# A change to a kernel

A Trainium2 kernel in raw Bass. Each change is traced through the code before it is run; then its result is given, and at the end why.

## The inputs

From the reference program:

~~~python
D_MODEL = 1024
BATCH = 1
SEQ = 1024
DEPTH = 2
N_MIXERS = 2
N_CONV_LAYERS = (DEPTH + N_MIXERS - 1) // N_MIXERS
N_MLA_LAYERS = DEPTH // N_MIXERS
CONV_WIDTH = 3
N_HEADS = 8
Q_LORA_RANK = 384
KV_LORA_RANK = 256
QK_NOPE_DIM = 128
QK_ROPE_DIM = 64
QK_HEAD_DIM = QK_NOPE_DIM + QK_ROPE_DIM
V_HEAD_DIM = 128
LATENT_DIM = Q_LORA_RANK + KV_LORA_RANK + QK_ROPE_DIM
ROPE_THETA = 10000.0
Q_BLOCK = 128
N_GROUPS = 8
EXPERTS_PER_GROUP = 8
N_EXPERTS = N_GROUPS * EXPERTS_PER_GROUP
TOP_K = 2
D_FF_EXPERT = 384
MOE_BLOCK = 128
RMS_EPS = 1e-6
MAX_POS_OFFSET = 1024
kernel_name = 'hybrid_conv_mla_hier_moe_encoder'
_drawn_inputs = setup_inputs
def setup_inputs(seed: int = 0) -> dict:
    key = jax.random.key(seed)
    ks = iter(jax.random.split(key, 32))
    f32 = jnp.float32
    def w(shape, fan_in):
        return jax.random.normal(next(ks), shape, f32) * (fan_in ** -0.5)
    def gain(shape):
        return 1.0 + 0.02 * jax.random.normal(next(ks), shape, f32)
    x = jax.random.normal(next(ks), (BATCH, SEQ, D_MODEL), f32)
    offsets = jax.random.randint(next(ks), (BATCH, 1), 0, MAX_POS_OFFSET, dtype=jnp.int32)
    positions = offsets + jnp.arange(SEQ, dtype=jnp.int32)[None, :]
    nc, nm, L = N_CONV_LAYERS, N_MLA_LAYERS, DEPTH
    return {
        'x': x,
        'positions': positions,
        'conv_norm_w': gain((nc, D_MODEL)),
        'conv_w_in': w((nc, D_MODEL, 3 * D_MODEL), D_MODEL),
        'conv_k': w((nc, CONV_WIDTH, D_MODEL), CONV_WIDTH),
        'conv_w_out': w((nc, D_MODEL, D_MODEL), D_MODEL),
        'mla_norm_w': gain((nm, D_MODEL)),
        'mla_w_down': w((nm, D_MODEL, LATENT_DIM), D_MODEL),
        'mla_q_lat_norm': gain((nm, Q_LORA_RANK)),
        'mla_kv_lat_norm': gain((nm, KV_LORA_RANK)),
        'mla_w_q_up': w((nm, Q_LORA_RANK, N_HEADS * QK_HEAD_DIM), Q_LORA_RANK),
        'mla_w_kv_up': w((nm, KV_LORA_RANK, N_HEADS * (QK_NOPE_DIM + V_HEAD_DIM)), KV_LORA_RANK),
        'mla_q_head_norm': gain((nm, QK_HEAD_DIM)),
        'mla_k_head_norm': gain((nm, QK_HEAD_DIM)),
        'mla_w_out': w((nm, N_HEADS * V_HEAD_DIM, D_MODEL), N_HEADS * V_HEAD_DIM),
        'ffn_norm_w': gain((L, D_MODEL)),
        'router_w_group': w((L, D_MODEL, N_GROUPS), D_MODEL),
        'router_b_group': 0.01 * jax.random.normal(next(ks), (L, N_GROUPS), f32),
        'router_w_expert': w((L, D_MODEL, N_EXPERTS), D_MODEL),
        'router_b_expert': 0.01 * jax.random.normal(next(ks), (L, N_EXPERTS), f32),
        'exp_w_gate': w((L, N_EXPERTS, D_MODEL, D_FF_EXPERT), D_MODEL),
        'exp_w_up': w((L, N_EXPERTS, D_MODEL, D_FF_EXPERT), D_MODEL),
        'exp_w_down': w((L, N_EXPERTS, D_FF_EXPERT, D_MODEL), D_FF_EXPERT),
    }
def setup_inputs(seed=0):
    import zlib
    import numpy as np
    out = dict(_drawn_inputs(seed))
    spreads = {}
    factors = {'mla_norm_w': 8.0,
     'mla_q_lat_norm': 8.0,
     'mla_kv_lat_norm': 8.0,
     'mla_q_head_norm': 8.0,
     'mla_k_head_norm': 8.0,
     'router_b_group': 5.728,
     'router_b_expert': 4.174}
    for name, (base, spread) in spreads.items():
        noise = np.random.default_rng([zlib.crc32(name.encode()), seed]).standard_normal(out[name].shape)
        drawn = base * np.exp(spread * noise) if base else spread * noise
        out[name] = __import__('jax').numpy.asarray(drawn.astype(out[name].dtype))
    for name, factor in factors.items():
        out[name] = (out[name] * factor).astype(out[name].dtype)
    return out
~~~

## The kernel

This version passes the check below. Parts that the changes do not touch are left out, as marked.

~~~python
from contextlib import ExitStack
import numpy as np
import concourse.bass as bass
from concourse import mybir
F32 = mybir.dt.float32
I32 = mybir.dt.int32
BF16 = mybir.dt.bfloat16
F32R = mybir.dt.float32r
ALU = mybir.AluOpType
ACT = mybir.ActivationFunctionType
X = mybir.AxisListType.X
P = 128
D, S = 1024, 1024
KD = D // P
NT = S // P
EPS = 1e-6
BANK = 512
NE, NG, EG = 64, 8, 8
NL = NG + NE
FF = 384
KF = FF // P
RANKS = 64
MAXR = 2 * S // RANKS
NH, NOPE, ROPE, VD = 8, 128, 64, 128
QD = NOPE + ROPE
QL, KVL = 384, 256
LAT = QL + KVL + ROPE
KQ, KKV = QL // P, KVL // P
HIGH, LOW = 0, 1
PARTS = ((HIGH, HIGH), (HIGH, LOW), (LOW, HIGH))
Y_RING = 6
AHEAD, DOWN_AHEAD = 8, 8
GU_SLOTS, DOWN_SLOTS = 4, 2
def wait(eng, sem, value):
    if isinstance(value, int) and value <= 0:
        return
    eng.wait_ge(sem, value)
# ... lines 38 to 40 left out
    def at(self, base):
        self.base, self.n = base, 0
    def mark(self, ins):
        ins.then_inc(self.sem, 1)
        self.n += 1
    def sync(self, ins=None):
        if ins is not None:
            self.mark(ins)
        self.eng.wait_ge(self.sem, self.base + self.n)
class Core:
    def __init__(self, nc, ins, out, ctx):
        self.nc, self.ins, self.out = nc, ins, out
        def sb(name, shape, dt=F32):
            return ctx.enter_context(nc.sbuf_tensor(name, shape, dt))
# ... lines 55 to 61 left out
        self.turned = sb("turned", [P, 2, KD, P])
        self.logits = sb("logits", [P, NT, NL])
        self.w_router = sb("w_router", [P, KD, NL])
        self.ident = sb("ident", [P, P])
        self.before = sb("before", [P, P], BF16)
        self.ones = sb("ones", [P, P], BF16)
        self.rank_of_col = sb("rank_of_col", [P, 2, RANKS])
        self.row_plus_1 = sb("row_plus_1", [P, 1])
        self.from_last = sb("from_last", [P, EG])
        self.round_start = sb("round_start", [P, MAXR])
        self.upper_half = sb("upper_half", [P, 1])
# ... lines 73 to 79 left out
        self.xw = sb("xw", [P, 2, 4, 2])
        self.gather_idx = sb("gather_idx", [P, NE], I32)
        self.scatter_idx = sb("scatter_idx", [P, NE], I32)
# ... lines 83 to 92 stand in the diff
        self.coded = self.typed("coded", at, [P, 2, NT, 2, NE], BF16)
# ... lines 94 to 102 stand in the diff
        self.picked = sb("picked", [P, 3, NT, EG])
        self.bias = sb("bias", [P, NL])
        self.ps = ctx.enter_context(nc.psum_tensor("ps", [P, 8, BANK], F32))
        self.h_rows = nc.dram_tensor("h_rows", [S, D], F32, kind="Internal").ap()
        self.y_rows = nc.dram_tensor("y_rows", [2 * S, D], F32, kind="Internal").ap()
    def typed(self, name, at, shape, dt, place=None):
# ... lines 109 to 112 left out
        at = [0]
        place = self.arena[:, 0:self.arena_words] if place is None else place
        words = place.shape[1]
        def piece(*shape):
            n = int(np.prod(shape))
            a = place[:, at[0]:at[0] + n]
            at[0] += n
            assert at[0] <= words, (at[0], words)
            if len(shape) == 2:
                a = a.rearrange("p (a b) -> p a b", b=shape[1])
            elif len(shape) == 3:
                a = a.rearrange("p (a b c) -> p a b c", b=shape[1], c=shape[2])
            elif len(shape) == 4:
                a = a.rearrange("p (a b c d) -> p a b c d", b=shape[1], c=shape[2], d=shape[3])
            return a
        piece.at = at
        return piece
def bc(ap, axis, n):
    a = ap.unsqueeze(axis)
    shape = list(a.shape)
    shape[axis] = n
    return a.broadcast_to(shape)
# ... lines 135 to 144 left out
class Norm:
    def __init__(self, c, sems, which, route, banks, logit_bank=None, split=None):
# ... lines 147 to 149 left out
        def sems(name):
            return named(f"{name}_{which}")
# ... lines 152 to 154 left out
        self.rows_ready = sems("norm_rows_ready")
# ... lines 156 to 189 left out
        act.activation(row, xt, ACT.Copy, scale=c.rstd[:, t:t + 1]).then_inc(self.rows_ready, 1)
# ... lines 191 to 234 left out
    def dve_evacuate_split(self, dve, t):
        c = self.c
        cols = slice(t * P, (t + 1) * P)
# ... lines 238 to 242 left out
        for g in range(2):
            dve.wait_ge(self.high_ready, 2 * t + g + 1)
            for j in range(4):
                k = 4 * g + j
                ins = dve.scalar_tensor_tensor(out=self.split[:, 1, k, cols], in0=c.ps[:, self.banks[g], j * P:(j + 1) * P],
# ... lines 248 to 253 left out
        at = (t % 2) * P
# ... lines 255 to 260 left out
    def act_logits(self, act, t):
        c = self.c
        act.wait_ge(self.logits_ready, t + 1)
        act.wait_ge(self.rstd_ready, t + 1)
# ... lines 265 to 280 stand in the diff
                step.sync()
        def reduce(out, a, op, wait_=True):
            step.mark(dve.tensor_reduce(out, a, X, op))
            if wait_:
# ... lines 285 to 330 stand in the diff
        self.gate_up_loaded = [self.sems(f"gate_up_loaded{i}") for i in range(GU_SLOTS)]
        self.down_loaded = [self.sems(f"down_loaded{i}") for i in range(DOWN_SLOTS)]
        self.piece = c.carve()
# ... lines 334 to 348 left out
class OutProjection:
    def __init__(self, c, sems, norm, dram, yT, w_out, w_high, w_low, y_split, experts):
        self.experts = experts
        self.c, self.norm, self.dram, self.yT, self.y_split = c, norm, dram, yT, y_split
# ... lines 353 to 377 left out
    def low_w(self, eng, h):
        for q in range(2):
            eng.wait_ge(self.w_high_ready, 2 * h + q + 1)
            ks = slice(4 * q, 4 * q + 4)
            eng.tensor_tensor(self.w_low[:, h, ks, :], self.w_out[:, h, ks, :], self.w_high[:, h, ks, :],
                              ALU.subtract).then_inc(self.w_low_ready[h], 1)
    def act_program(self, act):
# ... lines 385 to 396 left out
        for t in range(NT + 1):
# ... lines 398 to 401 left out
            if t < NT:
                act.wait_ge(self.x_added, 2 * t + 2)
                self.norm.act_squares(act, t)
                self.norm.act_rows(act, t)
    def pool_program(self, pool):
        def low_y(t):
# ... lines 408 to 414 stand in the diff
                low_y(t + 2)
            self.norm.pool_rstd(pool, t)
    def dve_program(self, dve):
        c = self.c
        def add(t, h):
# ... lines 420 to 425 left out
        dve.memset(c.earlier[:, 0, :], 0.0).then_inc(self.earlier_cleared, 1)
        dve.wait_ge(self.earlier_cleared, 1)
# ... lines 428 to 443 stand in the diff
            n = 2 * t + h
            wait(pe, self.x_added, n - 3)
            bank = c.ps[:, n % 4, :]
# ... lines 447 to 472 left out
def load_router(eng, c, layer, sem):
    eng.dma_start(c.bias[:, 0:NG], c.ins["router_b_group"][layer].partition_broadcast(P)).then_inc(sem, 16)
    eng.dma_start(c.bias[:, NG:NL], c.ins["router_b_expert"][layer].partition_broadcast(P)).then_inc(sem, 16)
    eng.dma_start(c.w_router[:, :, 0:NG],
# ... lines 477 to 483 stand in the diff
    w_split = c.typed("w_split", 2 * KD * S, [P, 3, 2, KD, P], F32R)
    piece = c.carve(c.whole_arena[:, 2 * KD * S + 6 * KD * P:])
    w_raw = piece(2, KD, P)
# ... lines 487 to 492 left out
    piece = c.carve(c.rows[:, :, :].rearrange("p a d -> p (a d)"))
# ... lines 494 to 518 left out
    with nc.Block() as block:
        @block.sync
        def _(sp):
# ... lines 522 to 537 left out
            for layer in range(2):
                for half in range(2):
# ... lines 540 to 545 stand in the diff
# ... lines 546 to 705 left out
class LatentPlaces:
    LOW_AT, HIGH_AT, RING_AT, EARLY_AT = 7296, 7296 + KD * LAT, 7296 + 2 * KD * LAT, 23680
    def __init__(self, c, sems):
# ... lines 709 to 715 left out
        self.y_pair = (ring(c.arena[:, self.RING_AT:self.RING_AT + 4 * D]) + ring(hT[:, 4 * D:8 * D])
# ... lines 717 to 724 stand in the diff
# ... lines 725 to 731 left out
    def load_small(self, sp):
        c, ins, loaded = self.c, self.c.ins, self.small_loaded
        sp.dma_start(c.pos_i[:, :], ins["positions"][0].rearrange("(t p) -> p t", p=P)).then_inc(loaded, 16)
        sp.dma_start(self.lat_gain[:, 0:KQ], ins["mla_q_lat_norm"][0].rearrange("(k p) -> p k", p=P)).then_inc(loaded, 16)
        sp.dma_start(self.lat_gain[:, KQ:KQ + KKV],
                     ins["mla_kv_lat_norm"][0].rearrange("(k p) -> p k", p=P)).then_inc(loaded, 16)
# ... lines 738 to 745 stand in the diff
    def act_high(self, act):
        for k in range(KD):
            act.activation(self.w_high[:, k, :], self.w_lat[:, k, :], ACT.Copy,
# ... lines 749 to 755 left out
def moe_phase(c, layer, experts, places=None):
    nc, ins = c.nc, c.ins
    sems = Sems(nc, f"moe{layer}")
    piece, w_gate_up, w_down = experts.piece, experts.gate_up, experts.down
# ... lines 760 to 766 left out
    rank = piece(2, NT)
    gates = c.gates
# ... lines 769 to 774 stand in the diff
    y_pair = c.arena[:, 0:Y_RING * 2 * D].rearrange("p (r k d) -> p r k d", r=Y_RING, k=2)
    gather_idx, scatter_idx, col_idx, n_rounds = c.gather_idx, c.scatter_idx, c.col_idx, c.n_rounds
    cleared = sems("cleared")
    w_gate_up_loaded, w_down_loaded = experts.gate_up_loaded, experts.down_loaded
    route_step = sems("route_step")
# ... lines 780 to 782 left out
    onehot_ready = sems("onehot_ready")
    idx_products = sems("idx_products")
    idx_ready = sems("idx_ready")
# ... lines 786 to 791 left out
    y_stored = sems("y_stored")
# ... lines 793 to 796 left out
    gate_up_copied = sems("gate_up_copied")
# ... lines 798 to 810 left out
    def free(g):
        return done(g - 2)
# ... lines 813 to 819 left out
    with nc.Block() as block:
        @block.sync
        def _(sp):
# ... lines 823 to 846 left out
# ... lines 847 to 853 stand in the diff
            else:
                sp.wait_ge(y_stored, count * NE + AHEAD)
# ... lines 856 to 952 left out
        def _(dve):
# ... lines 954 to 957 left out
            def tt(out, a, b, op):
                step.sync(dve.tensor_tensor(out, a, b, op))
            def red(out, a, op):
# ... lines 961 to 970 stand in the diff
            dve.tensor_copy(n_rounds[:, :], t_[0][:, 1:2]).then_inc(rounds_ready, 1)
            def make_gates():
                group, first, second = (c.picked[:, i, :, :] for i in range(3))
# ... lines 974 to 985 left out
                for k in range(2):
# ... lines 987 to 993 stand in the diff
                dve.tensor_tensor(xT[:, slot, :, :, :].rearrange("p j h m -> p (j h) m"),
                                  c.ps[:, slot, :].rearrange("p (a m) -> p a m", m=RANKS),
                                  bc(c.xw[:, layer, :, :].rearrange("p j h -> p (j h)"), 2, RANKS),
                                  ALU.mult).then_inc(xT_ready, 1)
            def expert_h(g, slot):
                dve.wait_ge(silu_ready, g + done(0))
                dve.wait_ge(y_products, g + down_done(-2))
                turned = c.ps[:, 4 + slot, 0:FF].rearrange("p (j m) -> p j m", m=P)
                dve.tensor_tensor(hidden[:, slot, :, :], silu[:, slot, :, :], turned[:, :, RANKS:P],
                                  ALU.mult).then_inc(hidden_ready, 1)
# ... lines 1004 to 1030 stand in the diff
                    e = pair * 2
# ... lines 1032 to 1052 left out
        def _(pe):
# ... lines 1054 to 1065 stand in the diff
                pe.wait_ge(gather_done[slot], g * 8 + (16 - 8 * slot))
                pe.wait_ge(xT_ready, g + free(0))
# ... lines 1068 to 1089 left out
            def down(g, slot):
# ... lines 1091 to 1093 left out
                for j in range(KF):
                    for half in range(2):
                        last_ = pe.matmul(c.ps[half * RANKS:(half + 1) * RANKS, 6 + slot, :], hidden[:, slot, j, :],
                                          w_down[:, slot, j, half * BANK:(half + 1) * BANK],
# ... lines 1098 to 1109 stand in the diff
                    turn_x(g + 1, (n + 1) % 2)
                    down(g - 1, (n - 1) % 2)
                    turn_h(g, n % 2)
# ... lines 1113 to 1118 stand in the diff
                        expert(g0 + turn * GU_SLOTS + n, n)
# ... lines 1120 to 1127 left out
def attention_phase(c, experts, places):
    nc, ins = c.nc, c.ins
    sems = Sems(nc, "mla")
    piece = c.carve(c.whole_arena)
# ... lines 1132 to 1135 left out
    K_SETS = 3
    k_split = c.typed("k_split", heads_at, [P, 2, K_SETS, S], F32R)
    q_split = c.typed("q_split", heads_at + 2 * K_SETS * S, [P, 2, 2, S], F32R)
# ... lines 1139 to 1141 left out
    piece = c.carve(c.whole_arena[:, v_at + 4 * NT * VD + 4 * NT * P:])
    piece_t, rope_gain = places.piece_t, places.rope_gain
    lat_gain, qk_gain = places.lat_gain, places.qk_gain
    piece_r = c.carve(c.rows[:, 2:4, :].rearrange("p a d -> p (a d)"))
    k_rope = piece_t(NT, ROPE)
    cos_q = piece_t(NT, ROPE)
    sin_q = piece_t(NT, ROPE)
# ... lines 1149 to 1155 stand in the diff
    head_rstd = piece_t(2, 2)
# ... lines 1157 to 1184 left out
    oT = c.hT
# ... lines 1186 to 1191 stand in the diff
    sin_out = sems("sin_out")
# ... lines 1193 to 1209 left out
    raw_copied = sems("raw_copied")
    head_squares = sems("head_squares")
# ... lines 1212 to 1222 stand in the diff
    qkT_ready = sems("qkT_ready")
    qk_high_ready = sems("qk_high_ready")
# ... lines 1225 to 1227 left out
    exps = sems("exps")
# ... lines 1229 to 1236 left out
    norm = Norm(c, sems, 3, True, (5, 6), logit_bank=7)
# ... lines 1238 to 1250 left out
    TILES = NH * NT
    AHEAD_UP, AHEAD_TURN = NT + 1, NT
    with nc.Block() as block:
        @block.sync
        def _(sp):
            def load_head(h, slot):
# ... lines 1257 to 1260 left out
                sp.dma_start(w_kv[:, slot, :, :], w[:, :, bass.ds(h, 1), :].rearrange("p k a m -> p (k a) m")
# ... lines 1262 to 1267 stand in the diff
            with sp.Fori(1, NH // 2) as pair:
# ... lines 1269 to 1276 left out
        def _(pool):
# ... lines 1278 to 1285 left out
            def head_tile(p):
                h, i, slot = p // NT, p % NT, p % 2
                pool.wait_ge(head_var_ready, p + 1)
                pool.tensor_tensor(head_rstd[:, slot, :], head_var[:, slot, :], c.minus_half[:, 0:2],
                                   ALU.pow).then_inc(head_rstd_ready, 1)
                pool.wait_ge(raw_copied, p + 1)
# ... lines 1292 to 1297 stand in the diff
                                   head_rstd[:, slot, 1:2], None, ALU.mult).then_inc(rows_scaled, 1)
                if i == 0:
                    wait(pool, pair_products, 4 * (h - 1))
# ... lines 1301 to 1309 left out
        def _(act):
# ... lines 1311 to 1358 left out
            def exp(s):
                slot = s % 2
                act.wait_ge(bias_ready, s + 1)
                wait(act, probs_turned[1], s - 1)
                act.activation(probs[:, slot, :], c.ps[:, 2 * slot:2 * slot + 2, :].rearrange("p a b -> p (a b)"),
                               ACT.Exp, bias=minus_max[:, slot, :], scale=SCALE,
                               accum_out=row_sum[:, slot, :]).then_inc(exps, 1)
# ... lines 1366 to 1369 left out
            def high_probs(s):
                for g, used in enumerate((half_products, pair_products)):
                    act.wait_ge(probs_turned[g], s + 1)
                    wait(act, used, s // 2)
                    act.activation(probsT[:, HIGH, 4 * g:4 * g + 4, (s % 2) * P:(s % 2 + 1) * P],
                                   c.ps[:, PROB_BANKS[g], :].rearrange("p (a m) -> p a m", m=P),
                                   ACT.Copy).then_inc(p_high_ready[g], 1)
            def copy_out(q):
# ... lines 1378 to 1393 stand in the diff
            act.wait_ge(pair_products, 4 * NH)
            out_projection.act_program(act)
        @block.vector
        def _(dve):
# ... lines 1398 to 1486 left out
            def find_var(p):
# ... lines 1488 to 1490 left out
                dve.tensor_tensor(head_sum2[:, slot, :], head_sumsq[:, slot, :], k_rope_sumsq[:, p % NT, :],
                                  ALU.add).then_inc(head_step, 1)
                dve.wait_ge(head_step, p + 1)
                dve.tensor_scalar(head_var[:, slot, :], head_sum2[:, slot, :], 1.0 / QD, EPS,
# ... lines 1495 to 1528 stand in the diff
                dve.tensor_reduce(row_max[:, slot, :], c.ps[:, 2 * slot:2 * slot + 2, :].rearrange("p a b -> p (a b)"),
# ... lines 1530 to 1533 left out
            def low_probs(s, g):
                dve.wait_ge(p_high_ready[g], s + 1)
                out = slice((s % 2) * P, (s % 2 + 1) * P)
                dve.tensor_tensor(probsT[:, LOW, 4 * g:4 * g + 4, out],
                                  c.ps[:, PROB_BANKS[g], :].rearrange("p (a m) -> p a m", m=P),
                                  probsT[:, HIGH, 4 * g:4 * g + 4, out], ALU.subtract).then_inc(p_low_ready[g], 1)
            def invert(s):
                dve.wait_ge(exps, s + 1)
                dve.reciprocal(row_rec[:, s % 2, :], row_sum[:, s % 2, :]).then_inc(rec_ready, 1)
# ... lines 1543 to 1550 left out
# ... lines 1551 to 1574 stand in the diff
            def turn_latents(t):
                pe.wait_ge(lat_scaled, 3 * t + 3)
                for g, (k0, n) in enumerate(((0, KQ), (KQ, KKV))):
                    wait(pe, latT_ready, 2 * t + g - 1)
# ... lines 1579 to 1674 left out
            for s in range(TILES):
# ... lines 1676 to 1684 left out
                if s + AHEAD_TURN < TILES:
                    wait(pe, p_low_ready[0], s)
                    turn_qk(s + AHEAD_TURN, 5)
            turn_probs(TILES - 1, TILES)
# ... lines 1689 to 1694 stand in the diff
def build_trunk(nc, ins, out):
    with ExitStack() as ctx:
# ... lines 1697 to 1704 stand in the diff
# ... lines 1705 to 1721 left out
~~~

## The check

Each version is built for the chip and then run in the instruction-level simulator with its race detector on. The run must end, and the outputs must be finite and agree with the reference within bounds. A version can fail by a data race, a semaphore race, a deadlock, NaN or inf, wrong values, a read of memory that it has not written, or a refusal by the build. The simulator fills memory that was never written with NaN and refuses most reads of bytes that still belong to an earlier tile.

## Change 1, to the kernel above

~~~diff
--- before.py
+++ after.py
@@ -83,10 +83,11 @@
         self.col_idx = sb("col_idx", [P, 4, 1], I32)
         self.n_rounds = sb("n_rounds", [P, 1], I32)
         self.pos_i = sb("pos_i", [P, NT], I32)
+        self.attn_gain = sb("attn_gain", [P, KQ + KKV + 4])
         self.arena_words = 28300
         self.arena_at = -(-nc.sbuf_base // 32) * 32
         self.arena = sb("arena", [P, self.arena_words])
-        self.route_words = 2900
+        self.route_words = 3196
         piece = self.carve(self.arena[:, self.arena_words - self.route_words:])
         self.chosen = piece(2, NT, NE)
         at = self.arena_words - self.route_words + 2 * NT * NE
@@ -94,9 +95,9 @@
         self.both = self.typed("both", at + 2 * NT * NE, [P, NT, NE], BF16)
         self.earlier = self.typed("earlier", at + 2 * NT * NE + NT * NE // 2, [P, NT + 1, NE], BF16)
         piece(2 * NT * NE + NT * NE // 2 + (NT + 1) * NE // 2)
-        self.route_big = piece(3, NE)
-        self.route_small = piece(8, EG)
-        self.route_tiny = piece(8)
+        self.route_big = piece(2, 2, NE)
+        self.route_small = piece(8, 2, EG)
+        self.route_tiny = piece(8, 2)
         self.whole_arena = self.arena[:, :]
         self.arena_words -= self.route_words
         self.exps = sb("exps", [P, 2, NT, EG])
@@ -265,16 +266,18 @@
         at = (t % 2) * P
         act.activation(c.logits[:, t, :], c.ps[:, self.logit_bank, at:at + NL],
                        ACT.Copy, scale=c.rstd[:, t:t + 1]).then_inc(self.logits_copied, 1)
-    def dve_route(self, dve, t, part=None):
+    def dve_route(self, dve, t):
         c = self.c
         step = Chain(dve, self.route_step)
-        step.at(t * self.ROUTE_STEPS)
-        lg = c.logits[:, t, 0:NG]
-        le = c.logits[:, t, NG:NL].rearrange("p (g j) -> p g j", j=EG)
-        big = [c.route_big[:, i, :].rearrange("p (g j) -> p g j", j=EG) for i in range(3)]
-        small = [c.route_small[:, i, :] for i in range(8)]
-        tiny = [c.route_tiny[:, i:i + 1] for i in range(8)]
-        group, first, second = (c.picked[:, i, t, :] for i in range(3))
+        step.at(t // 2 * self.ROUTE_STEPS)
+        ts = slice(t, t + 2)
+        lg = c.logits[:, ts, 0:NG]
+        le = c.logits[:, ts, NG:NL].rearrange("p t (g j) -> p t g j", j=EG)
+        big = [c.route_big[:, i, :, :].rearrange("p t (g j) -> p t g j", j=EG) for i in range(2)]
+        small = [c.route_small[:, i, :, :] for i in range(8)]
+        tiny = [c.route_tiny[:, i, :] for i in range(8)]
+        group, first, second = (c.picked[:, i, ts, :] for i in range(3))
+        bias_g, bias_e = bc(c.bias[:, 0:NG], 1, 2), c.bias[:, NG:NL].rearrange("p (g j) -> p g j", j=EG)
         def tt(out, a, b, op, wait_=True):
             step.mark(dve.tensor_tensor(out, a, b, op))
             if wait_:
@@ -285,46 +288,43 @@
                 step.sync()
         def first_largest(out, values, s, m):
             reduce(m, values, ALU.max)
-            step.sync(dve.scalar_tensor_tensor(out=s, in0=values, scalar=m, in1=c.from_last[:, :],
-                                               op0=ALU.is_equal, op1=ALU.mult))
+            tt(s, values, bc(m, 2, EG), ALU.is_equal)
+            tt(s, s, bc(c.from_last[:, :], 1, 2), ALU.mult)
             reduce(m, s, ALU.max)
-            step.sync(dve.tensor_scalar(out, s, m, None, ALU.is_equal))
-        if part != 1:
-            dve.wait_ge(self.logits_copied, t + 1)
-            wait(dve, self.route_step, t * self.ROUTE_STEPS)
-            reduce(tiny[0], lg, ALU.max, False)
-            tt(small[0], lg, c.bias[:, 0:NG], ALU.add)
-            first_largest(group, small[0], small[1], tiny[1])
-            tt(big[0], le, bc(group, 2, EG), ALU.mult, False)
-            tt(big[1], bc(group, 2, EG), c.bias[:, NG:NL].rearrange("p (g j) -> p g j", j=EG), ALU.mult)
-            reduce(small[2], big[0].rearrange("p g j -> p j g"), ALU.add, False)
-            reduce(small[3], big[1].rearrange("p g j -> p j g"), ALU.add, False)
-            step.mark(dve.tensor_scalar(c.exps[:, 0, t, :], lg, tiny[0], None, ALU.subtract))
-            step.sync()
-            tt(small[4], small[2], small[3], ALU.add, False)
-            reduce(tiny[2], small[2], ALU.max)
-            step.mark(dve.tensor_scalar(c.exps[:, 1, t, :], small[2], tiny[2], None, ALU.subtract))
-            first_largest(first, small[4], small[5], tiny[3])
-            assert step.n == self.FIRST_STEPS, step.n
-            if part == 0:
-                return
-        step.n = self.FIRST_STEPS
+            tt(out, s, bc(m, 2, EG), ALU.is_equal)
+        dve.wait_ge(self.logits_copied, t + 2)
+        wait(dve, self.route_step, t // 2 * self.ROUTE_STEPS)
+        reduce(tiny[0], lg, ALU.max, False)
+        tt(small[0], lg, bias_g, ALU.add)
+        first_largest(group, small[0], small[1], tiny[1])
+        tt(big[0], le, bc(group, 3, EG), ALU.mult, False)
+        tt(big[1], bc(group, 3, EG), bc(bias_e, 1, 2), ALU.mult)
+        reduce(small[2], big[0].rearrange("p t g j -> p t j g"), ALU.add, False)
+        reduce(small[3], big[1].rearrange("p t g j -> p t j g"), ALU.add, False)
+        tt(c.exps[:, 0, ts, :], lg, bc(tiny[0], 2, EG), ALU.subtract)
+        tt(small[4], small[2], small[3], ALU.add, False)
+        reduce(tiny[2], small[2], ALU.max)
+        tt(c.exps[:, 1, ts, :], small[2], bc(tiny[2], 2, EG), ALU.subtract, False)
+        first_largest(first, small[4], small[5], tiny[3])
         step.sync(dve.scalar_tensor_tensor(out=small[6], in0=first, scalar=-1e30, in1=small[4],
                                            op0=ALU.mult, op1=ALU.add))
         first_largest(second, small[6], small[7], tiny[4])
         for k, pick in enumerate((first, second)):
-            tt(c.chosen[:, k, t, :].rearrange("p (g j) -> p g j", j=EG), bc(group, 2, EG), bc(pick, 1, NG),
+            tt(c.chosen[:, k, ts, :].rearrange("p t (g j) -> p t g j", j=EG), bc(group, 3, EG), bc(pick, 2, NG),
                ALU.mult, False)
         step.sync()
-        tt(c.both[:, t, :], c.chosen[:, 0, t, :], c.chosen[:, 1, t, :], ALU.add, False)
+        tt(c.both[:, ts, :], c.chosen[:, 0, ts, :], c.chosen[:, 1, ts, :], ALU.add, False)
         for k in range(2):
-            step.mark(dve.tensor_scalar(c.coded[:, k, t, 0, :], c.chosen[:, k, t, :], float(k * NT + t), None, ALU.mult))
-            step.mark(dve.tensor_scalar(c.coded[:, k, t, 1, :], c.chosen[:, k, t, :], c.row_plus_1[:, 0:1], None,
+            at = 2 * (k * NT + t)
+            tiles = c.round_start[:, at:at + 4].rearrange("p (t a) -> p t a", a=2)[:, :, 0]
+            tt(c.coded[:, k, ts, 0, :], c.chosen[:, k, ts, :], bc(tiles, 2, NE), ALU.mult, False)
+            step.mark(dve.tensor_scalar(c.coded[:, k, ts, 1, :], c.chosen[:, k, ts, :], c.row_plus_1[:, 0:1], None,
                                         ALU.mult))
         step.sync()
-        tt(c.earlier[:, t + 1, :], c.earlier[:, t, :], c.both[:, t, :], ALU.add)
+        for u in (t, t + 1):
+            tt(c.earlier[:, u + 1, :], c.earlier[:, u, :], c.both[:, u, :], ALU.add)
         assert step.n == self.ROUTE_STEPS, step.n
-    ROUTE_STEPS, FIRST_STEPS = 31, 18
+    ROUTE_STEPS = 35
 class ExpertWeights:
     def __init__(self, c, layer):
         self.sems = Sems(c.nc, f"weights{layer}")
@@ -408,7 +408,6 @@
             pool.wait_ge(self.y_high_ready, t)
             pool.tensor_tensor(self.y_split[:, t % 2, LOW], self.yT[:, :, t * P:(t + 1) * P],
                                self.y_split[:, t % 2, HIGH], ALU.subtract).then_inc(self.y_low_ready, 1)
-        self.low_w(pool, 1)
         low_y(1)
         for t in range(NT):
             if t + 2 < NT:
@@ -428,16 +427,16 @@
         for t in range(NT + 1):
             if t < NT:
                 add(t, 0)
+            if t == 0:
+                self.low_w(dve, 1)
             if t >= 1:
                 self.norm.dve_evacuate_x(dve, t - 1, 1)
             if t < NT:
                 add(t, 1)
                 self.norm.dve_evacuate_x(dve, t, 0)
                 self.norm.dve_var(dve, t)
-            if t == NT:
-                self.norm.dve_route(dve, t - 2, 1)
-            if t >= 1:
-                self.norm.dve_route(dve, t - 1, 0 if t == NT - 1 else None)
+            if t >= 2 and t % 2 == 0:
+                self.norm.dve_route(dve, t - 2)
     def pe_program(self, pe, y_ready):
         c = self.c
         def product(t, h):
@@ -477,7 +476,7 @@
                   c.ins["router_w_group"][layer].rearrange("(k p) g -> p k g", p=P)).then_inc(sem, 16)
     eng.dma_start(c.w_router[:, :, NG:NL],
                   c.ins["router_w_expert"][layer].rearrange("(k p) e -> p k e", p=P)).then_inc(sem, 16)
-def conv_phase(c, experts):
+def conv_phase(c, experts, places):
     nc, ins = c.nc, c.ins
     sems = Sems(nc, "conv")
     hT_split = c.typed("hT_split", 0, [P, 2, KD, S], F32R)
@@ -540,6 +539,7 @@
                     sp.dma_start(c.xw[:, layer, :, half],
                                  ins["ffn_norm_w"][layer].rearrange("(p h j) -> h p j", h=2, j=4)[half]).then_inc(small_loaded, 16)
             load_router(sp, c, 0, small_loaded)
+            places.load_small(sp)
             def load_units(pair, n):
                 for v in range(n):
                     sp.wait_ge(w_low_ready, 6 * pair + v + 1)
@@ -717,8 +717,8 @@
                        + ring(c.rows[:, :, :].rearrange("p a d -> p (a d)")))
         self.hT_split = c.typed("hT_tile_split", 0, [P, 2, 2, KD, P], F32R, c.hT_at)
         piece = c.carve(c.turned[:, :, :, :].rearrange("p a k m -> p (a k m)"))
-        self.lat_gain = piece(KQ + KKV)
-        self.qk_gain = piece(4)
+        self.lat_gain = c.attn_gain[:, 0:KQ + KKV]
+        self.qk_gain = c.attn_gain[:, KQ + KKV:]
         self.rope_gain = c.rope_gain
         self.piece_t = piece
         self.sems = sems
@@ -738,8 +738,7 @@
         for i, name in enumerate(("mla_q_head_norm", "mla_k_head_norm")):
             sp.dma_start(self.qk_gain[:, 2 * i:2 * i + 1], ins[name][0, 0:NOPE].rearrange("(p a) -> p a", a=1)).then_inc(loaded, 16)
             sp.dma_start(self.rope_gain[:, i, :], ins[name][0, NOPE:QD].partition_broadcast(P)).then_inc(loaded, 16)
-        load_router(sp, c, 1, loaded)
-    SMALL = 11
+    SMALL = 7
     def load_y(self, sp, t):
         src = self.c.y_rows.rearrange("(k t p) d -> t p k d", k=2, p=P)[t]
         sp.dma_start(self.y_pair[t % Y_RING], src).then_inc(self.y_loaded[t % Y_RING], 16)
@@ -769,6 +768,7 @@
     idx_f = piece(4, NE)
     tiny = piece(16, NT)
     by_pick = piece(2, NT, EG)
+    IDX_BANK = 3
     onehot = c.typed(f"onehot{layer}", 0, [P, 2 * NT, P], BF16, c.turned_at)
     by_rank = c.typed(f"by_rank{layer}", NT * P, [P, 2 * NT * NE], F32, c.turned_at)
     chosen, coded, earlier = c.chosen, c.coded, c.earlier
@@ -847,7 +847,6 @@
             last_down(63)
             if not last:
                 places.load_w(sp)
-                places.load_small(sp)
                 sp.wait_ge(y_stored, count * NE + AHEAD)
                 for t in range(Y_RING):
                     places.load_y(sp, t)
@@ -961,10 +960,16 @@
                 step.sync(dve.tensor_reduce(out, a, X, op))
             tok_counts = c.ps[:, 0, :].rearrange("p (t e) -> p t e", e=NE)
             chosen_counts = by_rank.rearrange("p (k t e) -> p k t e", k=2, e=NE)
+            rank_all = rank.rearrange("p k t -> p (k t)")
+            def find_ranks(r):
+                dve.tensor_tensor(onehot, bc(rank_all, 2, P),
+                                  bc(c.rank_of_col[:, :, :].rearrange("p a b -> p (a b)"), 1, 2 * NT),
+                                  ALU.is_equal).then_inc(onehot_ready, 1)
             dve.wait_ge(counted, 1)
             tt(chosen_counts, chosen, bc(tok_counts, 1, 2), ALU.mult)
             red(rank, chosen_counts, ALU.add)
             dve.wait_ge(counted, 2)
+            find_ranks(0)
             red(t_[0][:, 0:1], c.ps[:, 1, 0:NE], ALU.max)
             step.sync(dve.tensor_scalar(idx_f[:, 0, 0:MAXR], c.round_start[:, :], t_[0][:, 0:1], None, ALU.is_lt))
             red(t_[0][:, 1:2], idx_f[:, 0, 0:MAXR], ALU.add)
@@ -987,7 +992,7 @@
                     tt(t_[12], t_[8 + k], t_[11], ALU.mult)
                     tt(gates[:, k, :], t_[12], t_[7], ALU.mult)
             count = rounds(dve)
-            PER_ROUND = 8
+            PER_ROUND = 5
             def expert_x(g, slot):
                 dve.wait_ge(x_turned, g + done(0))
                 dve.wait_ge(gate_up_products, g + free(0))
@@ -1004,27 +1009,18 @@
             with dve.Fori(0, count) as r:
                 in_round = Chain(dve, round_step)
                 in_round.at(r * PER_ROUND)
+                code = c.ps[:, IDX_BANK, FF:FF + NE]
                 dve.wait_ge(idx_products, r + 1)
-                rank_all = rank.rearrange("p k t -> p (k t)")
-                dve.tensor_tensor(onehot, bc(rank_all, 2, P),
-                                  bc(c.rank_of_col[:, :, :].rearrange("p a b -> p (a b)"), 1, 2 * NT),
-                                  ALU.is_equal).then_inc(onehot_ready, 1)
-                dve.wait_ge(onehot_ready, r + 1)
-                in_round.mark(dve.tensor_scalar(rank_all, rank_all, -float(RANKS), None, ALU.add))
-                dve.wait_ge(idx_products, r + 2)
-                in_round.sync(dve.tensor_copy(idx_f[:, 1, :], c.ps[:, 0, NE:2 * NE]))
-                in_round.sync(dve.scalar_tensor_tensor(out=idx_f[:, 0, :], in0=c.ps[:, 0, 0:NE], scalar=float(P),
-                                                       in1=idx_f[:, 1, :], op0=ALU.mult, op1=ALU.add))
-                code = idx_f[:, 0, :]
-                in_round.mark(dve.tensor_scalar(idx_f[:, 1, :], code, 2.0, c.upper_half[:, 0:1], ALU.mult, ALU.add))
-                in_round.mark(dve.tensor_scalar(idx_f[:, 2, :], code, 0.5, 1e6, ALU.is_lt, ALU.mult))
-                in_round.sync(dve.tensor_scalar(idx_f[:, 3, :], code, float(S) + 0.5, -2.0 * S, ALU.is_gt, ALU.mult))
-                in_round.sync(dve.tensor_tensor(idx_f[:, 1, :], idx_f[:, 1, :], idx_f[:, 2, :], ALU.add))
-                in_round.sync(dve.tensor_tensor(idx_f[:, 3, :], idx_f[:, 1, :], idx_f[:, 3, :], ALU.add))
+                in_round.mark(dve.tensor_scalar(idx_f[:, 0, :], code, 2.0, c.upper_half[:, 0:1], ALU.mult, ALU.add))
+                in_round.mark(dve.tensor_scalar(idx_f[:, 1, :], code, 0.5, 1e6, ALU.is_lt, ALU.mult))
+                in_round.sync(dve.tensor_scalar(idx_f[:, 2, :], code, float(S) + 0.5, -2.0 * S, ALU.is_gt, ALU.mult))
+                in_round.sync(dve.tensor_tensor(idx_f[:, 3, :], idx_f[:, 0, :], idx_f[:, 1, :], ALU.add))
+                dve.wait_ge(y_stored, r * NE + AHEAD)
+                dve.tensor_tensor(gather_idx[:, :], idx_f[:, 3, :], idx_f[:, 2, :], ALU.add).then_inc(idx_ready, 1)
+                dve.tensor_copy(scatter_idx[:, :], idx_f[:, 3, :]).then_inc(idx_ready, 1)
+                in_round.sync(dve.tensor_scalar(rank_all, rank_all, -float(RANKS), None, ALU.add))
                 assert in_round.n == PER_ROUND
-                dve.wait_ge(y_stored, r * NE + AHEAD)
-                dve.tensor_copy(gather_idx[:, :], idx_f[:, 3, :]).then_inc(idx_ready, 1)
-                dve.tensor_copy(scatter_idx[:, :], idx_f[:, 1, :]).then_inc(idx_ready, 1)
+                find_ranks(r + 1)
                 g0 = r * NE
                 expert_x(g0, 0)
                 with dve.Fori(0, NE // 2 - 1) as pair:
@@ -1054,12 +1050,20 @@
             for s in (x_turned, gate_up_products, h_turned):
                 pe.sem_inc(s, AHEAD)
             pe.sem_inc(y_products, DOWN_AHEAD)
-            pe.sem_inc(idx_products, 1)
             tok = c.ps[:, 0, :]
             pe.matmul(tok, c.before[:, :], c.both[:, :, :].rearrange("p t e -> p (t e)"), start=True, stop=False)
             pe.matmul(tok, c.ones[:, :], earlier[:, 0:NT, :].rearrange("p t e -> p (t e)"),
                       start=False, stop=True).then_inc(counted, 1)
             pe.matmul(c.ps[:, 1, 0:NE], c.ones[:, :], earlier[:, NT, :], start=True, stop=True).then_inc(counted, 1)
+            def index_products(r):
+                pe.wait_ge(onehot_ready, r + 1)
+                for n in range(2 * NT):
+                    for part in range(2):
+                        last_ = pe.matmul(c.ps[:, IDX_BANK, FF:FF + NE], onehot[:, n, :],
+                                          coded[:, n // NT, n % NT, part, :], start=(n + part == 0),
+                                          stop=(n == 2 * NT - 1 and part == 1))
+                last_.then_inc(idx_products, 1)
+            index_products(0)
             count = rounds(pe)
             pe.wait_ge(cleared, 1)
             def turn_x(g, slot):
@@ -1098,12 +1102,6 @@
                                           start=(j == 0), stop=(j == KF - 1))
                 last_.then_inc(y_products, 1)
             with pe.Fori(0, count) as r:
-                pe.wait_ge(onehot_ready, r + 1)
-                for n in range(2 * NT):
-                    last_ = pe.matmul(c.ps[:, 0, 0:2 * NE], onehot[:, n, :],
-                                      coded[:, n // NT, n % NT, :, :].rearrange("p a e -> p (a e)"),
-                                      start=(n == 0), stop=(n == 2 * NT - 1))
-                last_.then_inc(idx_products, 1)
                 g0 = r * NE
                 def expert(g, n):
                     gate_and_up(g, n % 2, n % GU_SLOTS)
@@ -1113,6 +1111,8 @@
                 turn_x(g0, 0)
                 gate_and_up(g0, 0, 0)
                 turn_x(g0 + 1, 1)
+                pe.wait_ge(gate_up_copied, g0 + free(1))
+                index_products(r + 1)
                 turn_h(g0, 0)
                 with pe.Fori(0, NE // GU_SLOTS - 1) as turn:
                     for n in range(1, GU_SLOTS + 1):
@@ -1149,7 +1149,7 @@
     q_k_rows = piece_r(2, 4, P)
     raw = piece_r(2, QD + NOPE + VD)
     junk = (piece_t(QD + NOPE), c.logits[:, :, :].rearrange("p t n -> p (t n)")[:, 0:QD + NOPE])
-    rot = piece(3, ROPE)
+    rot = piece(4, ROPE)
     head_sumsq = piece_t(2, 2)
     head_sum2 = piece_t(2, 2)
     head_var = piece_t(2, 2)
@@ -1186,6 +1186,7 @@
     HR = ROPE // 2
     SCALE = float(QD) ** -0.5
     head_w_loaded = [sems(f"head_w_loaded{i}") for i in range(2)]
+    router_loaded = sems("router_loaded")
     freq_set = sems("freq_set")
     trig_step = sems("trig_step")
     sin_in = sems("sin_in")
@@ -1212,11 +1213,12 @@
     head_step = sems("head_step")
     head_var_ready = sems("head_var_ready")
     head_rstd_ready = sems("head_rstd_ready")
-    rows_normed = sems("rows_normed")
     rot_step = sems("rot_step")
     rows_ready = sems("rows_ready")
     v_copied = sems("v_copied")
     rows_scaled = sems("rows_scaled")
+    rope_scaled = sems("rope_scaled")
+    q_high_ready = sems("q_high_ready")
     v_high_ready = sems("v_high_ready")
     gain_joined = sems("gain_joined")
     qk_turned = sems("qk_turned")
@@ -1262,6 +1264,7 @@
                              ).then_inc(head_w_loaded[slot], 16)
             load_head(0, 0)
             load_head(1, 1)
+            load_router(sp, c, 1, router_loaded)
             for t in range(Y_RING, NT):
                 sp.wait_ge(x_squares, t - Y_RING + 1)
                 places.load_y(sp, t)
@@ -1292,6 +1295,9 @@
                 pool.wait_ge(head_rstd_ready, p + 1)
                 wait(pool, qk_turned, p - 1)
                 q_row, k_row, k_rot = (q_k_rows[:, slot, j, :] for j in (0, 2, 3))
+                wait(pool, rot_step, 3 * (p - 1))
+                pool.tensor_scalar(rot[:, 2 + slot, :], raw[:, slot, NOPE:QD], head_rstd[:, slot, 0:1], None,
+                                   ALU.mult).then_inc(rope_scaled, 1)
                 pool.tensor_scalar(q_row, raw[:, slot, 0:NOPE], head_rstd[:, slot, 0:1], None, ALU.mult)
                 pool.tensor_scalar(k_row, raw[:, slot, QD:QD + NOPE], head_rstd[:, slot, 1:2], None, ALU.mult)
                 pool.tensor_scalar(k_rot.rearrange("p (a m) -> p a m", a=2), bc(k_rope[:, i, :], 1, 2),
@@ -1378,16 +1384,30 @@
                 act.wait_ge(pair_products, q + 1)
                 act.activation(oT[:, q // 4, (q % 4) * 2 * P:(q % 4 + 1) * 2 * P], c.ps[:, 7, 0:2 * P],
                                ACT.Copy).then_inc(pair_copied, 1)
+            def high_q(p, bank):
+                act.wait_ge(qk_turned, p + 1)
+                act.activation(q_split[:, HIGH, :, p % NT * P:(p % NT + 1) * P],
+                               c.ps[:, bank, 0:2 * P].rearrange("p (j m) -> p j m", m=P),
+                               ACT.Copy).then_inc(q_high_ready, 1)
             for p in range(AHEAD_UP):
                 squares(p)
+                if p >= 2:
+                    high_q(p - 2, 5 + p % 2)
+            high_q(NT - 1, 5 + (NT - 1) % 2)
             for s in range(TILES):
-                if s % 2 == 1 and s > 1:
-                    copy_out(s // 2 - 1)
-                if s > 0:
+                if s % 2 == 1:
+                    exp(s)
+                    if s > 1:
+                        copy_out(s // 2 - 1)
                     high_probs(s - 1)
-                exp(s)
+                else:
+                    if s > 0:
+                        high_probs(s - 1)
+                    exp(s)
                 if s + AHEAD_UP < TILES:
                     squares(s + AHEAD_UP)
+                if s + AHEAD_TURN < TILES:
+                    high_q(s + AHEAD_TURN, 5)
                 divide(s)
             high_probs(TILES - 1)
             copy_out(TILES // 2 - 1)
@@ -1495,34 +1515,29 @@
                                   ALU.mult, ALU.add).then_inc(head_var_ready, 1)
             def rotate(p):
                 slot, i = p % 2, p % NT
-                dve.wait_ge(head_rstd_ready, p + 1)
-                dve.wait_ge(raw_copied, p + 1)
+                dve.wait_ge(rope_scaled, p + 1)
                 wait(dve, qk_turned, p - 1)
-                rope_in = rot[:, 0, :]
-                dve.tensor_scalar(rope_in, raw[:, slot, NOPE:QD], head_rstd[:, slot, 0:1], None,
-                                  ALU.mult).then_inc(rows_normed, 1)
-                dve.wait_ge(rows_normed, p + 1)
-                dve.tensor_tensor(rot[:, 1, 0:HR], rope_in[:, HR:], sin_q[:, i, 0:HR], ALU.mult).then_inc(rot_step, 1)
-                dve.tensor_tensor(rot[:, 1, HR:], rope_in[:, 0:HR], sin_q[:, i, HR:], ALU.mult).then_inc(rot_step, 1)
-                dve.tensor_tensor(rot[:, 2, :], rope_in, cos_q[:, i, :], ALU.mult).then_inc(rot_step, 1)
+                rope_in = rot[:, 2 + slot, :]
+                dve.tensor_tensor(rot[:, 0, 0:HR], rope_in[:, HR:], sin_q[:, i, 0:HR], ALU.mult).then_inc(rot_step, 1)
+                dve.tensor_tensor(rot[:, 0, HR:], rope_in[:, 0:HR], sin_q[:, i, HR:], ALU.mult).then_inc(rot_step, 1)
+                dve.tensor_tensor(rot[:, 1, :], rope_in, cos_q[:, i, :], ALU.mult).then_inc(rot_step, 1)
                 dve.wait_ge(rot_step, 3 * p + 3)
-                dve.tensor_tensor(q_k_rows[:, slot, 1, :].rearrange("p (a m) -> p a m", a=2), bc(rot[:, 1, :], 1, 2),
-                                  bc(rot[:, 2, :], 1, 2), ALU.add).then_inc(rows_ready, 1)
+                dve.tensor_tensor(q_k_rows[:, slot, 1, :].rearrange("p (a m) -> p a m", a=2), bc(rot[:, 0, :], 1, 2),
+                                  bc(rot[:, 1, :], 1, 2), ALU.add).then_inc(rows_ready, 1)
                 dve.wait_ge(rows_ready, p + 1)
             def split_qk(p, bank):
                 par, cols = p // NT % 2, slice(p % NT * P, (p % NT + 1) * P)
                 turned = c.ps[:, bank, :].rearrange("p (j m) -> p j m", m=P)
                 dve.wait_ge(qk_turned, p + 1)
                 q_high, k_high = q_split[:, HIGH, :, cols], k_split[:, par, 0:2, cols]
-                dve.tensor_copy(q_high, turned[:, 0:2, :]).then_inc(qk_high_ready, 1)
                 dve.tensor_tensor(k_high, turned[:, 2:4, :], bc(qk_gain[:, 2:4], 2, P), ALU.mult).then_inc(qk_high_ready, 1)
-                dve.wait_ge(qk_high_ready, 2 * p + 1)
-                dve.tensor_tensor(q_split[:, LOW, :, cols], turned[:, 0:2, :], q_high, ALU.subtract)
-                dve.wait_ge(qk_high_ready, 2 * p + 2)
+                dve.wait_ge(qk_high_ready, p + 1)
                 dve.scalar_tensor_tensor(out=k_split[:, par, 2, cols], in0=turned[:, 2, :], scalar=qk_gain[:, 2:3],
                                          in1=k_high[:, 0, :], op0=ALU.mult, op1=ALU.subtract)
                 below = k_high[ROPE:P, 1, :]
-                dve.tensor_tensor(below, turned[ROPE:P, 3, :], below, ALU.subtract).then_inc(qkT_ready, 1)
+                dve.tensor_tensor(below, turned[ROPE:P, 3, :], below, ALU.subtract)
+                dve.wait_ge(q_high_ready, p + 1)
+                dve.tensor_tensor(q_split[:, LOW, :, cols], turned[:, 0:2, :], q_high, ALU.subtract).then_inc(qkT_ready, 1)
             def find_max(s):
                 slot = s % 2
                 dve.wait_ge(scores, s + 1)
@@ -1551,24 +1566,27 @@
             split_qk(NT - 1, 5 + (NT - 1) % 2)
             for s in range(TILES):
                 find_max(s)
-                if s > 0 and s % 2 == 0:
+                if s % 2 == 1:
+                    if s + AHEAD_TURN < TILES:
+                        rotate(s + AHEAD_TURN)
+                    invert(s)
                     low_probs(s - 1, 0)
-                if s + AHEAD_TURN < TILES:
-                    rotate(s + AHEAD_TURN)
-                if s % 2 == 1:
-                    low_probs(s - 1, 0)
-                if s > 0:
                     low_probs(s - 1, 1)
-                if s % 2 == 0:
+                else:
+                    if s > 0:
+                        low_probs(s - 1, 0)
+                    if s + AHEAD_TURN < TILES:
+                        rotate(s + AHEAD_TURN)
+                    if s > 0:
+                        low_probs(s - 1, 1)
                     invert(s)
                 if s + AHEAD_TURN < TILES:
                     split_qk(s + AHEAD_TURN, 5)
-                if s % 2 == 1:
-                    invert(s)
                 if s + AHEAD_UP < TILES:
                     find_var(s + AHEAD_UP)
             for g in range(2):
                 low_probs(TILES - 1, g)
+            dve.wait_ge(router_loaded, 16 * 4)
             out_projection.dve_program(dve)
         @block.tensor
         def _(pe):
@@ -1689,6 +1707,7 @@
             for part in range(2):
                 weigh(TILES // 2 - 1, part)
             pe.wait_ge(pair_copied, 4 * NH)
+            pe.wait_ge(router_loaded, 16 * 4)
             out_projection.pe_program(pe, lambda: None)
     sems.all += places.sems.all
     sems.clear()
@@ -1697,8 +1716,8 @@
         ctx.enter_context(nc.allow_non_contiguous_dma(reason="gains of a few KiB, one to a partition"))
         c = Core(nc, ins, out, ctx)
         experts = [ExpertWeights(c, layer) for layer in range(2)]
-        conv_phase(c, experts[0])
         places = LatentPlaces(c, Sems(nc, "latent"))
+        conv_phase(c, experts[0], places)
         moe_phase(c, 0, experts[0], places)
         attention_phase(c, experts[1], places)
         moe_phase(c, 1, experts[1])
~~~

### Trace

1. Hunks in order.
   - Core: new `attn_gain` [P, 9]; `route_words` 2900 to 3196; route scratch holds two tiles.
   - `dve_route`: a pair of tiles, 35 steps.
   - OutProjection: `low_w(1)` moves from pool to DVE; routing runs on even `t`.
   - `load_small` moves to conv, SMALL 11 to 7; the layer 1 router load moves to attention under `router_loaded`.
   - MoE: index products go to bank 3 columns 384 to 447, one round ahead; PER_ROUND 8 to 5.
   - Attention: pool scales the rope rows into `rot[:, 2 + slot]`; ACT makes the high part of q (`high_q`); ACT and DVE orders change; `rows_normed` goes, `rope_scaled` and `q_high_ready` come.

2. Route space. `chosen` takes 1024 words, `coded` 1024, `both` 256, `earlier` 288, big 2·2·64 = 256, small 128, tiny 16: 2992 in 3196. `arena_words` falls to 25104. `EARLY_AT` = 23680 leaves 1424 words below it; what is placed there is left out. The new tensor adds 36 bytes.

3. Step count.
   - tiny0 1, small0 2, first `first_largest` 7, big 9, small2 and small3 11, exps0 12, small4 13, tiny2 14, exps1 15.
   - Second `first_largest` 20, masking 21, third 26, chosen 28, both 29, coded 33, earlier 35.
   - That equals `ROUTE_STEPS = 35`, and bases t // 2 · 35 match.
   - Unsynced steps are always followed by a synced one before their reader: `small[4]`, for example, is covered by the sync after `tiny[2]`.
   - `s` is overwritten in place after a sync, and `m` is reduced again only after its reader's sync.

4. Are the tile codes right? `at = 2 * (k * NT + t)` peaks at 28, so `at:at + 4` ends at MAXR = 32. With `round_start` holding multiples of RANKS, as its comparison with the largest count requires, every second entry is 128·(k·8+t). The largest, 1920, is exact in bf16, and row + 1 is at most 128. Two matmul parts add them in fp32, giving the old `tile * P + row + 1`.

5. Routing order. At t = 2, `dve_evacuate_x(1, 1)` precedes `dve_route(0)`, which needs `logits_copied` 2. At t = 8, tile 7 is evacuated before `dve_route(6)`. No wait precedes its producer on DVE.

6. `low_w(dve, 1)` stands between `add(0, 0)` and `add(0, 1)`. Product (1, 1) is the first that needs it, and add (0, 1) needs product (0, 1). It waits on `w_high_ready` 3 and 4 from ACT, whose projection program in attention starts after `pair_products` 4·NH. Both operands stay those of the former pool op.

7. Gains. `load_small` issues 1 + 2 + 4 = 7 DMAs, matching SMALL. Their new home is no longer `turned`, which onehot occupies during MoE. `load_router` issues four DMAs; DVE and PE both wait for 64 before the projection that uses bias and router weights. Layer 0's routing is finished two blocks earlier.

8. MoE, r = 0.
   - `find_ranks(0)` raises `onehot_ready` to 1. PE's `index_products(0)` waits 1 and raises `idx_products` to 1. DVE waits r + 1 = 1.
   - The first three index operations read bank 3, and the third syncs all of them.
   - `rank_all` is lowered and synced, then `find_ranks(1)` overwrites onehot. Is PE still reading it? `idx_products` 1 says those matmuls completed.
   - PE waits `onehot_ready` 2 before overwriting the code, so DVE's reads are finished.
   - Five marks match PER_ROUND. A middle round shifts each count by one; the last makes one spare product that nobody reads.

9. Does bank 3 collide with the odd expert's gate and up? `gate_up_copied >= g0 + free(1)` asks for expert g0 - 1, the last odd slot. Later gate products use `start=True`, which on the Trainium skill's PSUM page clears bits, not data, so the code survives provided the output ends at column FF, as the reserved columns suggest; that line is left out. At the next round DVE has passed `expert_h` of the last expert, behind `silu_ready`. Gather and scatter indices are written after `y_stored`, and the algebra is unchanged: +1e6 for empty, -2S for the second pick.

10. Rope. Pool waits `rot_step` 3(p - 1), which is exactly the end of rotate(p - 2), the last reader of that slot. For p = 2 it is 3. DVE waits `rope_scaled` p + 1; the closing `rows_ready` wait protects `rot[:, 0]` and `rot[:, 1]`. Pool's later `rows_scaled` increment follows its rope, q and k reads of `raw` in every core's order.

11. Can `high_q` deadlock? In the prologue `high_q(p - 2)` follows `squares(p)`; turning p - 2 needs its rows and `qkT_ready` p - 3, both from earlier steps. For s = 1: ACT does exp(1), high_probs(0), squares(10), high_q(9), divide(1). DVE does find_max(1), rotate(9), invert(1), low_probs(0), split_qk(9), find_var(10). `p_low_ready[0]` 1 releases turn_qk(9), and nothing printed points backward. For s = 2, high_probs(1) precedes exp(2) and low_probs(1, 0) releases turn_qk(10). At s = 55 the last is high_q(63).

12. Is `q_split` overwritten while scores read it? high_q(s + 8) follows exp(s) on ACT, which follows the scores of s. `qkT_ready` is now raised by the low q, after `q_high_ready` p + 1, so bank 5 and the operands are released only when both engines have finished.

13. Bank 5 within one tile: `high_q` and `split_qk` both start on `qk_turned` p + 1. ACT reads columns 0 to 255 while DVE reads 256 to 511, with no order between them. The Trainium skill's PSUM page says two engines reading one bank and quadrant together raise a collision on silicon, reads included. Both are reads of disjoint bytes, so no memory race between accesses arises; whether the simulator's detector models read against read is not stated. This stays open and is the one real exposure.

14. Weighing: counts, reuse and ordering close wherever lines are printed. The riskiest access is the paired read of bank 5; `dve.wait_ge(q_high_ready, p + 1)` closes its release and the dependent subtraction, but not the overlap of the reads. The forecast is a pass, with a PSUM bank conflict as the likeliest failure.

Verdict before the run: it passes the check (chance of passing: 62 in 100).

### Result

The version failed with a data race.

~~~text
PsumBankConflict: PSUM bank conflict (core 0): DVE READ(ps) and the earlier Activation READ(ps) both use PSUM bank 5, partitions 0-31, and nothing orders them: the earlier instruction is Activation instruction #384 and engine DVE is only synchronized with Activation instructions through #382.
Prior Instruction I-4942 : ACT Activation wait:S[mla_qk_turned]>=1 out=[dt.float32r@q_split_3801_set:[[4096, 128], [1024, 2], [1, 128]]] in=[dt.float32@ps_set+2560:[[4096, 128], [1, 256]], 0, 1, 0] func=ActivationFunctionType.Copy  update:S[mla_q_high_ready]++1
Current Instruction I-6506 : DVE TensorTensor wait:S[mla_qk_turned]>=1 out=[dt.float32r@k_split_3800_set:[[6144, 128], [1024, 2], [1, 128]]] in=[dt.float32@ps_set+2816:[[4096, 128], [1, 256]], dt.float32@attn_gain_set+7:[[9, 128], [1, 2], [0, 128]]] op=AluOpType.mult  update:S[mla_qk_high_ready]++1
~~~

## Trying a fix

Step 13 found this fault. The message's Activation I-4942 is the first `high_q`, reading `ps_set+2560`, and DVE I-6506 is the `k_high` multiply, reading `ps_set+2816`. Both wait only for `mla_qk_turned` 1. The repair is to wait for `q_high_ready` before the first DVE read.

~~~diff
--- before.py
+++ after.py
@@ -1530,4 +1530,5 @@
                 turned = c.ps[:, bank, :].rearrange("p (j m) -> p j m", m=P)
                 dve.wait_ge(qk_turned, p + 1)
+                dve.wait_ge(q_high_ready, p + 1)
                 q_high, k_high = q_split[:, HIGH, :, cols], k_split[:, par, 0:2, cols]
                 dve.tensor_tensor(k_high, turned[:, 2:4, :], bc(qk_gain[:, 2:4], 2, P), ALU.mult).then_inc(qk_high_ready, 1)
@@ -1537,5 +1538,4 @@
                 below = k_high[ROPE:P, 1, :]
                 dve.tensor_tensor(below, turned[ROPE:P, 3, :], below, ALU.subtract)
-                dve.wait_ge(q_high_ready, p + 1)
                 dve.tensor_tensor(q_split[:, LOW, :, cols], turned[:, 0:2, :], q_high, ALU.subtract).then_inc(qkT_ready, 1)
             def find_max(s):
~~~

Every DVE read of the turned tile now follows the completed `high_q` of that tile, in bank 5 and in bank 6, and the low subtraction stays covered. `high_q` waits for nothing that `split_qk` raises before its old wait, so moving the wait adds no cycle, and no count changes. What remains is a second fault hidden behind the first: bank 3 sharing in MoE, or the left-out arena placements. A pass is more likely than not. Chance of passing: 80 in 100.

The patched version passed the check.

The run confirms that the moved wait removes the conflict and causes no deadlock in the simulator; the patched version was not run on a chip. The patch cures the fault: for each `p`, every Vector read of the turned bank follows the Scalar read. It gives up the overlap of those reads, which was the fault itself, and keeps `high_q`. One wait covers banks 5 and 6, since the prologue and the main loop share `split_qk`.

## Why change 1 failed

The deciding rule is on the Trainium skill's PSUM page: two engines may not use one bank and quadrant at once, reads included, and disjoint columns do not help. Before the change `dve.tensor_copy(q_high, turned[:, 0:2, :])` stood ahead of the k product, so one engine made all these reads. On a chip the page measures ScalarE read against VectorE read raising `PSUM_COLLISION` with mostly wrong data; this kernel itself was not run there.

The trace in hindsight. Step 13 found the pair and the rule, then set it aside because the bytes are disjoint and the detector's treatment of two reads was not stated. The result reports the bank conflict as a data race. Step 13 names only bank 5; in the prologue odd `p` has the same pair in bank 6, through `5 + (NT - 1) % 2` for the last tile.

Step 14 says that ordering closes wherever lines are printed, which is false: the unordered reads of `high_q` and `split_qk` are both printed. It named `dve.wait_ge(q_high_ready, p + 1)` as the closing line while admitting that it did not order the reads; a known open conflict was forecast as a pass.

Step 12 is right about the release of the bank and the operands.

Step 9 stands as far as the printed lines go: the Vector engine reads the index code in bank 3, and the safety against neighbouring accesses there rests on waits. The patched version keeps that code and passes in the simulator. Step 3's running counts and total of 35 stand.

To carry over. When a change moves one of several PSUM reads to another engine, check that a wait orders the two engines' accesses to that bank and quadrant, even when both only read and the columns are disjoint.
